# Rework of how the even rows of result 41 are recomputed, staged in `keep` and sent out in small DMAs

A Trainium2 kernel in Tile, reviewed for correctness before it was run.

## The reference

~~~python
import numpy as np
def setup_inputs():
    batch, n_heads, seq_t, seq_s, channels = 8, 12, 512, 512, 64
    return {
        "x": np.random.randn(batch, n_heads, seq_t, channels).astype(np.float32),
        "y": np.random.randn(batch, n_heads, seq_s, channels).astype(np.float32),
    }
def reference(x: np.ndarray, y: np.ndarray) -> np.ndarray:
    return np.einsum('bhtc,bhsc->bhts', x, y).astype(np.float32)
import numpy as _np_drawn
_drawn = setup_inputs
def setup_inputs():
    _np_drawn.random.seed(105514959)
    return _drawn()
~~~

## The kernel before

This version passed the check below.

~~~python
from contextlib import ExitStack
import concourse.bass as bass
import concourse.tile as tile
from concourse import bass_utils, mybir
from concourse._compat import with_exitstack
@with_exitstack
def kernel_body(
    ctx: ExitStack,
    tc: tile.TileContext,
    x: bass.AP,
    y: bass.AP,
    out: bass.AP,
):
    nc = tc.nc
    B, H, T, C = x.shape
    _, _, S, _ = y.shape
    P = 128
    G = 16
    Q = P // G
    R = T // Q
    NG = B * H // G
    NH = 2 * NG
    V = G // 4
    K = 8
    E = R // K
    D = 32
    SLOTS = 5
    TURNS = NH // 2
    SPLIT = V * NH - 2 * V + 1
    LEFT = 6
    N = (K - LEFT) * S
    GROUP = 4
    MANY = 4
    GROUPS = MANY * LEFT // GROUP
    BEHIND = {SPLIT: range(GROUPS // 2), SPLIT + 4: range(GROUPS // 2, GROUPS)}
    FEW = ((0, 4, 3), (5, 8, 4), (16, 24, 4))
    APART = Q
    TURN = 4 * V
    fp32 = mybir.dt.float32
    bf16 = mybir.dt.bfloat16
    u32 = mybir.dt.uint32
    COPY = mybir.ActivationFunctionType.Copy
    assert C == 2 * D and S == T and R == 2 * D and Q * V == D
    xv = x.rearrange("b h t c -> (b h t c)").rearrange("(g p n) -> g p n", p=P, n=R * C)
    yv = y.rearrange("b h t c -> (b h t c)").rearrange("(g p n) -> g p n", p=P, n=R * C)
    ov = out.rearrange("b h t s -> (b h t s)").rearrange(
        "(o u h q n) -> o h q u n", u=2, h=V, q=Q * E, n=K * S
    )
    sb = ctx.enter_context(tc.tile_pool(name="sb", bufs=1))
    ps = ctx.enter_context(tc.tile_pool(name="ps", bufs=1, space=bass.MemoryType.PSUM))
    slots = [sb.tile([P, K * S], fp32, name=f"slot{i}") for i in range(SLOTS)]
    keep = sb.tile([P, (NG - 1) * R * D + (2 * NG - 1) * R // 2 * D], u32, name="keep")
    xks = [
        keep[:, i * R * D:(i + 1) * R * D].bitcast(bf16).rearrange("p (r c) -> p r c", c=C)
        for i in range(NG - 1)
    ]
    y_places = [
        keep[:, (2 * (NG - 1) + i) * R // 2 * D:(2 * (NG - 1) + i + 1) * R // 2 * D]
        for i in range(2 * NG - 1)
    ]
    ybs = [y_places[:NG - 1], y_places[NG - 1:]]
    spare = sb.tile([P, 2, D], fp32, name="spare")
    xbs = [sb.tile([P, K * E * D], u32, name=f"xb{half}") for half in range(2)]
    xTs = [sb.tile([P, K * D * E], u32, name=f"xT{i}") for i in range(2)]
    yTs = [sb.tile([P, D * R // 2], u32, name=f"yT{i}") for i in range(2)]
    pms = [ps.tile([P, 4, S], fp32, name=f"pm{i}") for i in range(2)]
    engines = {"act": nc.scalar, "dve": nc.vector, "pool": nc.gpsimd, "pe": nc.tensor, "sp": nc.sync}
    sems, ticks, known, snaps, writer, readers = {}, {}, {e: {} for e in engines}, {}, {}, {}
    def need(name, points, known_by=None, held=None):
        best = {}
        for p, v in points:
            if known[name].get(p, 0) < v:
                best[p] = max(best.get(p, 0), v)
        for p, v in list(best.items()):
            if any(snaps[q, w].get(p, 0) >= v for q, w in best.items() if q != p):
                del best[p]
        if known_by is not None:
            assert all(p in dict(known_by) and v <= dict(known_by)[p] for p, v in best.items())
        for p, v in best.items():
            if held is not None:
                held.append((p, v))
            elif known_by is None:
                engines[name].wait_ge(sems[p], v)
            known[name][p] = v
            for q, w in snaps[p, v].items():
                known[name][q] = max(known[name].get(q, 0), w)
    lanes = {"act": ("act", *(f"ev{i}" for i in range(TURN))), "dve": ("dve", "tr0", "tr1")}
    def emit(name, make, reads=(), writes=(), dma=None, lane=None, known_by=None, held=None):
        points = [writer[r] for r in (*reads, *writes) if r in writer]
        points += [v for w in writes for v in readers.get(w, ())]
        if name == "pool" and name in ticks:
            points.append((name, ticks[name]))
        need(name, points, known_by, held)
        p, step = (lane or name, 1) if dma is None else (f"dma{dma}", 16)
        if p not in sems:
            sems[p] = tc.alloc_semaphore(p)
        if held is not None:
            held.append(make)
        elif make is not None:
            make().then_inc(sems[p], step)
        at = (p, ticks.get(p, 0) + step)
        ticks[p] = at[1]
        snaps[at] = {**known[name], p: at[1]}
        if dma is None:
            for q in lanes.get(name, (name,)):
                snaps[at][q] = ticks.get(q, 0)
        for r in reads:
            readers.setdefault(r, []).append(at)
        for w in writes:
            writer[w], readers[w] = at, []
    made_slots, loaded, held = [], {}, {}
    in_front = ["dve", "pool", "dve", "act"]
    def copy(name, dst, src, reads, writes):
        emit(
            name,
            lambda: nc.scalar.activation(dst, src, COPY)
            if name == "act"
            else engines[name].tensor_copy(dst, src),
            reads,
            writes,
        )
    def both(i):
        return [("slot", i, 0), ("slot", i, 1)]
    def slot():
        made_slots.append(len(made_slots) % SLOTS)
        return made_slots[-1]
    def load(n):
        i = loaded[n] = slot()
        emit(
            "sp",
            lambda: nc.sync.dma_start(slots[i], (yv if n % 2 else xv)[n // 2]),
            writes=both(i),
            dma=i,
        )
    def compress(n):
        i = loaded.pop(n)
        g = n // 2
        if n % 2 == 0:
            xk = g % (NG - 1)
            dst = xks[xk].rearrange("p r c -> p (r c)")
            copy("act", dst, slots[i], both(i), [("xk", xk)])
            return
        ys = slots[i].rearrange("p (r c) -> p r c", c=C)
        for half in range(2):
            b = g % (NG - 1 + half)
            yv2 = ybs[half][b].bitcast(bf16).rearrange("p (j c w) -> p j w c", j=R // 2, w=2)
            for ch in range(2):
                copy(
                    in_front[2 * half + ch],
                    yv2[ch * 64:(ch + 1) * 64],
                    ys[half * 64:(half + 1) * 64, :, ch * D:(ch + 1) * D].rearrange(
                        "p (j w) c -> p j w c", w=2
                    ),
                    both(i),
                    [("yb", half, b, ch)],
                )
    def mix(i, name, part):
        g, half = divmod(i, 2)
        ch, u = divmod(part, 2)
        lo = half * 64 + u * D
        xk = g % (NG - 1)
        xv2 = xbs[half].bitcast(bf16).rearrange("p (k e c u) -> p k e c u", k=K, e=E, u=2)
        copy(
            name,
            xv2[part * D:(part + 1) * D, :, :, :, u],
            xks[xk][lo:lo + D, :, ch * D:(ch + 1) * D].rearrange("p (e k) c -> p k e c", k=K),
            [("xk", xk)],
            [("xb", half, part)],
        )
    def transposes(i):
        g, half = divmod(i, 2)
        b = g % (NG - 1 + half)
        emit(
            "dve",
            lambda: nc.vector.transpose(
                xTs[half].rearrange("p (k r e) -> p k e r", k=K, e=E),
                xbs[half].rearrange("p (k e c) -> p k e c", k=K, e=E),
            ),
            [("xb", half, part) for part in range(4)],
            [("xT", half)],
        )
        emit(
            "dve",
            lambda: nc.vector.transpose(
                yTs[half].rearrange("p (r j) -> p j r", r=D),
                ybs[half][b].rearrange("p (j c) -> p j c", c=D),
            ),
            [("yb", half, b, ch) for ch in range(2)],
            [("yT", half)],
            lane=f"tr{half}",
        )
    def products(o, k):
        half, pm = o // V % 2, k // 4
        turn, at = divmod(2 * o + pm, TURN)
        emit("pe", None, [("xT", half), ("yT", half)], [("pm", pm)],
             known_by=[(f"ev{(at - 2) % TURN}", turn + 1), (f"tr{half}", turn + 1)])
    def four(j, pm):
        half, h = divmod(j, V)
        xT = xTs[half].bitcast(bf16).rearrange("p (k h m) -> p k h m", k=K, h=V)
        yT = yTs[half].bitcast(bf16)
        for b in range(4):
            last = nc.tensor.matmul(
                pms[pm][:, b, :], xT[:, 4 * pm + b, h, :], yT[:, h * S:(h + 1) * S],
                start=True, stop=True,
            )
        return last
    def all_products():
        with nc.tensor.Fori(1, TURNS + 1, 1) as t:
            for j in range(2 * V):
                if j % V == 0:
                    nc.tensor.wait_ge(sems[f"tr{j // V}"], t)
                for pm in range(2):
                    nc.tensor.wait_ge(sems[f"ev{(2 * j + pm - 2) % TURN}"], t)
                    four(j, pm).then_inc(sems["pe"], 1)
                for o in BEHIND:
                    if o % (2 * V) == j:
                        with nc.tensor.If(t == o // (2 * V) + 1):
                            for step in held[o]:
                                if callable(step):
                                    step().then_inc(sems["pe"], 1)
                                else:
                                    nc.tensor.wait_ge(sems[step[0]], step[1])
    kept = keep[:, :MANY * LEFT * S].bitcast(fp32)
    runs = kept.rearrange("p (j n) -> p j n", j=MANY)
    picked = keep[:, 3 * NG * R // 2 * D:].bitcast(bf16)[:, :MANY * LEFT * 96].rearrange(
        "p (j k m) -> p j k m", j=MANY, k=LEFT
    )
    places = [[("xk", i)] for i in range(NG - 1)]
    for i in range(0, NG - 1, 2):
        places.append([("yb", 0, b, ch) for b in (i, i + 1) if b < NG - 1 for ch in range(2)])
    def pick():
        half, h = divmod(SPLIT % (2 * V), V)
        xT = xTs[half].bitcast(bf16).rearrange("p (k h q u) -> p k h q u", k=K, h=V, u=2)
        under = [("yb", 1, b, ch) for b in range(NG - 3, NG - 1) for ch in range(2)]
        first = APART
        for lo, hi, many in FEW:
            rows = (hi - lo) * many
            emit(
                "dve",
                lambda: nc.vector.tensor_copy(
                    picked[:, :many, :, 4 * lo:4 * hi:4],
                    xT[:, K - LEFT:, h, first:first + rows, 0].rearrange("p k (j e) -> p j k e", j=many),
                ),
                [("xT", half)],
                [("picked", lo)] + (under if lo == 0 else []),
            )
            first += rows
    def pieces(o):
        half, h = divmod(SPLIT % (2 * V), V)
        yT = yTs[half].bitcast(bf16)
        held[o] = []
        for g in BEHIND[o]:
            pm = (g - BEHIND[o][0]) % 2
            def make(g=g, pm=pm):
                for b in range(GROUP):
                    j, k = divmod(g * GROUP + b, LEFT)
                    last = nc.tensor.matmul(
                        pms[pm][:96, b, :], picked[:, j, k, :], yT[:, h * S:(h + 1) * S],
                        start=True, stop=True,
                    )
                return last
            emit("pe", make, [("picked", lo) for lo, _, _ in FEW] + [("yT", half)], [("pm", pm)], held=held[o])
            copy(
                "act" if pm else "dve", kept[:96, g * GROUP * S:(g + 1) * GROUP * S],
                pms[pm].rearrange("p j s -> p (j s)")[:96],
                [("pm", pm)], places[g],
            )
        need("pe", [v for pm in range(2) for v in readers[("pm", pm)]], held=held[o])
    def send():
        dst = ov[SPLIT // V, SPLIT % V][:, 0, N:]
        first = APART
        for lo, hi, many in FEW:
            rows = (hi - lo) * many
            name = "pool" if lo else "sp"
            emit(
                name,
                lambda: engines[name].dma_start(
                    dst[first:first + rows].rearrange("(j e) n -> e j n", j=many),
                    runs[4 * lo:4 * hi - 3:4, :many],
                ),
                reads=[w for place in places for w in place],
                dma="side" if lo else "corner",
            )
            first += rows
    def store(o, s):
        i, h = divmod(o, V)
        to, src = ov[i, h], slots[s]
        parts = [(to, src)]
        if o == SPLIT:
            parts = [(to[:, 1], src[1::2]), (to[:, 0, :N], src[0::2, :N])]
            parts += [(to[i:APART:2, 0, N:], src[2 * i:2 * APART:4, N:]) for i in range(2)]
        for to, src in parts:
            emit("sp", lambda: nc.sync.dma_start(to, src), reads=both(s), dma=s)
    def result(o, s):
        for k in range(0, K, 4):
            pm = k // 4
            products(o, k)
            emit(
                "act",
                lambda: nc.scalar.activation(
                    slots[s][:, k * S:(k + 4) * S], pms[pm].rearrange("p j s -> p (j s)"), COPY
                ),
                [("pm", pm)],
                [("slot", s, pm)],
                lane=f"ev{(2 * o + pm) % TURN}",
            )
        store(o, s)
    def prepare(i):
        if i < NH:
            transposes(i)
        if i + 1 < NH:
            for part in range(4):
                mix(i + 1, "dve", part)
    with tc.tile_critical():
        for at in (TURN - 2, TURN - 1):
            sems[f"ev{at}"] = tc.alloc_semaphore(f"ev{at}")
            ticks[f"ev{at}"] = 1
            nc.scalar.sem_inc(sems[f"ev{at}"], 1)
        for g in range(SLOTS):
            load(g)
        emit(
            "pool",
            lambda: nc.gpsimd.dma_start(
                spare[0:17:4, :, :D // 2], xv[0, 0:5].rearrange("p (a b c) -> p a b c", a=2, c=D)[:, :, 0, :D // 2]
            ),
            writes=["spare"],
            dma="side",
        )
        for half, name in enumerate(("dve", "pool")):
            emit(
                name,
                lambda: engines[name].memset(xbs[half], 0.0),
                writes=[("xb", half, part) for part in range(4)],
            )
        front = []
        for n in range(2 * NG):
            if n == 11:
                result(3, slot())
            compress(n)
            mix(n // 4, "pool", n % 4)
            if n == 4:
                transposes(0)
            if n < 5:
                load(n + SLOTS)
            elif n in (6, 8):
                load(n // 2 + 7)
            elif n < 10:
                front.append(slot())
            if n > 7 and n < 11:
                result(n - 8, front[n - 8])
            if n == 9:
                transposes(1)
        prepare(2)
        for o in range(V, V * NH):
            result(o, slot())
            if o in BEHIND:
                pieces(o)
            if o == max(BEHIND):
                send()
            if o % V == V - 1:
                prepare(o // V + 2)
            if o == SPLIT - V - 1:
                pick()
        all_products()
        need("pool", [("dmaside", ticks["dmaside"])])
        need("dve", [("dmacorner", ticks["dmacorner"])])
        for i, name in enumerate(("dve", "dve", "dve", "dve", "act")):
            need(name, [(f"dma{i}", ticks[f"dma{i}"])])
_INS = ['x', 'y']
_OUTS = [((8, 12, 512, 512), 'float32')]
def kernel(**inputs):
    import numpy as _np
    import concourse.bacc as _bacc
    import concourse.tile as _tile
    from concourse import mybir as _mybir
    from concourse.bass_utils import run_bass_kernel_spmd as _run
    nc = _bacc.Bacc("TRN2", target_bir_lowering=False, num_devices=1)
    arrays, args = {}, []
    for name in _INS:
        a = _np.ascontiguousarray(inputs[name])
        if a.dtype.kind in "iu":
            a = a.astype(_np.int64)
        arrays[f"in_{name}_dram"] = a
        args.append(nc.dram_tensor(f"in_{name}_dram", a.shape, _mybir.dt.from_np(a.dtype), kind="ExternalInput").ap())
    for i, (shape, dtype) in enumerate(_OUTS):
        dt = _mybir.dt.from_np(_np.dtype(dtype))
        args.append(nc.dram_tensor(f"out_{i}_dram", shape, dt, kind="ExternalOutput").ap())
    with _tile.TileContext(nc) as tc:
        kernel_body(tc, *args)
    r = _run(nc, [arrays], core_ids=[0])
    got = tuple(r.results[0][f"out_{i}_dram"] for i in range(len(_OUTS)))
    return got[0]
~~~

## The change

For result `SPLIT` the slot store now carries only the `u=1` rows. All 64 `u=0` rows are recomputed from a packed stationary operand `picked` into 18 PSUM-bank-sized blocks, staged in the dead `xk` space as `kept`, and sent in five smaller DMAs from chosen partitions. Two of those DMAs go out on the Pool queue with a small dummy transfer, `step()`, between them. The dummy covers 5 partitions beside the 11 of each real transfer, so the second real transfer should start on the same DMA engine as the first.

~~~diff
--- before.py
+++ after.py
@@ -26,16 +26,14 @@
     D = 32
     SLOTS = 5
     TURNS = NH // 2
     SPLIT = V * NH - 2 * V + 1
-    LEFT = 6
-    N = (K - LEFT) * S
     GROUP = 4
-    MANY = 4
-    GROUPS = MANY * LEFT // GROUP
-    BEHIND = {SPLIT: range(GROUPS // 2), SPLIT + 4: range(GROUPS // 2, GROUPS)}
-    FEW = ((0, 4, 3), (5, 8, 4), (16, 24, 4))
-    APART = Q
+    MANY = 2
+    BANKS = MANY * K + 2
+    BEHIND = {SPLIT: range(3), SPLIT + 4: range(3, 5)}
+    APART = ((32, 4, 0), (33, 4, 8), (52, 11, 16), (53, 11, 38))
+    REST = 60
     TURN = 4 * V
     fp32 = mybir.dt.float32
     bf16 = mybir.dt.bfloat16
     u32 = mybir.dt.uint32
@@ -219,79 +217,96 @@
                                 if callable(step):
                                     step().then_inc(sems["pe"], 1)
                                 else:
                                     nc.tensor.wait_ge(sems[step[0]], step[1])
-    kept = keep[:, :MANY * LEFT * S].bitcast(fp32)
-    runs = kept.rearrange("p (j n) -> p j n", j=MANY)
-    picked = keep[:, 3 * NG * R // 2 * D:].bitcast(bf16)[:, :MANY * LEFT * 96].rearrange(
-        "p (j k m) -> p j k m", j=MANY, k=LEFT
-    )
-    places = [[("xk", i)] for i in range(NG - 1)]
-    for i in range(0, NG - 1, 2):
-        places.append([("yb", 0, b, ch) for b in (i, i + 1) if b < NG - 1 for ch in range(2)])
+    kept = keep[:, :BANKS * S].bitcast(fp32)
+    runs = kept[:, :MANY * K * S].rearrange("p (j n) -> p j n", j=MANY)
+    picked = keep[:, 3 * NG * R // 2 * D:].bitcast(bf16)[:, :BANKS * 96].rearrange("p (b m) -> p b m", b=BANKS)
     def pick():
         half, h = divmod(SPLIT % (2 * V), V)
-        xT = xTs[half].bitcast(bf16).rearrange("p (k h q u) -> p k h q u", k=K, h=V, u=2)
+        xT = xTs[half].bitcast(bf16).rearrange("p (k h q u) -> p k h q u", k=K, h=V, u=2)[:, :, h, :, 0]
         under = [("yb", 1, b, ch) for b in range(NG - 3, NG - 1) for ch in range(2)]
-        first = APART
-        for lo, hi, many in FEW:
-            rows = (hi - lo) * many
+        for at, (p, many, first) in enumerate(APART):
             emit(
                 "dve",
                 lambda: nc.vector.tensor_copy(
-                    picked[:, :many, :, 4 * lo:4 * hi:4],
-                    xT[:, K - LEFT:, h, first:first + rows, 0].rearrange("p k (j e) -> p j k e", j=many),
+                    picked[:, :MANY * K, p:p + 4 * many - 3:4].rearrange("p (j k) e -> p j k e", j=MANY),
+                    xT[:, :, first:first + MANY * many].rearrange("p k (j e) -> p j k e", j=MANY),
                 ),
                 [("xT", half)],
-                [("picked", lo)] + (under if lo == 0 else []),
-            )
-            first += rows
+                [("picked", at)] + (under if at == 0 else []),
+            )
+        emit(
+            "dve",
+            lambda: nc.vector.tensor_copy(
+                picked[:, MANY * K:, 32::4].rearrange("p b (r c) -> p b r c", c=4),
+                xT[:, :, REST:].rearrange("p (c b) r -> p b r c", b=2),
+            ),
+            [("xT", half)],
+            [("picked", len(APART))],
+        )
     def pieces(o):
         half, h = divmod(SPLIT % (2 * V), V)
         yT = yTs[half].bitcast(bf16)
         held[o] = []
         for g in BEHIND[o]:
             pm = (g - BEHIND[o][0]) % 2
-            def make(g=g, pm=pm):
-                for b in range(GROUP):
-                    j, k = divmod(g * GROUP + b, LEFT)
+            banks = range(g * GROUP, min(BANKS, (g + 1) * GROUP))
+            def make(banks=banks, pm=pm):
+                for b, bank in enumerate(banks):
                     last = nc.tensor.matmul(
-                        pms[pm][:96, b, :], picked[:, j, k, :], yT[:, h * S:(h + 1) * S],
+                        pms[pm][:96, b, :], picked[:, bank, :], yT[:, h * S:(h + 1) * S],
                         start=True, stop=True,
                     )
                 return last
-            emit("pe", make, [("picked", lo) for lo, _, _ in FEW] + [("yT", half)], [("pm", pm)], held=held[o])
+            emit(
+                "pe", make, [("picked", at) for at in range(len(APART) + 1)] + [("yT", half)],
+                [("pm", pm)], held=held[o],
+            )
             copy(
-                "act" if pm else "dve", kept[:96, g * GROUP * S:(g + 1) * GROUP * S],
-                pms[pm].rearrange("p j s -> p (j s)")[:96],
-                [("pm", pm)], places[g],
+                "act" if pm else "dve", kept[:96, banks[0] * S:(banks[-1] + 1) * S],
+                pms[pm].rearrange("p j s -> p (j s)")[:96, :len(banks) * S],
+                [("pm", pm)], [("xk", g)],
             )
         need("pe", [v for pm in range(2) for v in readers[("pm", pm)]], held=held[o])
+    def step(dma="side"):
+        emit(
+            "pool",
+            lambda: nc.gpsimd.dma_start(
+                spare[0:17:4, :, :D // 2], xv[0, 0:5].rearrange("p (a b c) -> p a b c", a=2, c=D)[:, :, 0, :D // 2]
+            ),
+            writes=["spare"],
+            dma=dma,
+        )
     def send():
-        dst = ov[SPLIT // V, SPLIT % V][:, 0, N:]
-        first = APART
-        for lo, hi, many in FEW:
-            rows = (hi - lo) * many
-            name = "pool" if lo else "sp"
+        dst = ov[SPLIT // V, SPLIT % V][:, 0]
+        for p, many, first in APART:
+            name = "sp" if many == 4 else "pool"
+            if first == APART[-1][2]:
+                step()
             emit(
                 name,
                 lambda: engines[name].dma_start(
-                    dst[first:first + rows].rearrange("(j e) n -> e j n", j=many),
-                    runs[4 * lo:4 * hi - 3:4, :many],
+                    dst[first:first + MANY * many].rearrange("(j e) n -> e j n", j=MANY),
+                    runs[p:p + 4 * many - 3:4],
                 ),
-                reads=[w for place in places for w in place],
-                dma="side" if lo else "corner",
-            )
-            first += rows
+                reads=[("xk", g) for g in range(NG - 1)],
+                dma="corner" if name == "sp" else "side",
+            )
+        emit(
+            "sp",
+            lambda: nc.sync.dma_start(
+                dst[REST:].rearrange("r (c n) -> (r c) n", c=4), kept[32:93:4, MANY * K * S:]
+            ),
+            reads=[("xk", g) for g in range(NG - 1)],
+            dma="corner",
+        )
     def store(o, s):
         i, h = divmod(o, V)
         to, src = ov[i, h], slots[s]
-        parts = [(to, src)]
         if o == SPLIT:
-            parts = [(to[:, 1], src[1::2]), (to[:, 0, :N], src[0::2, :N])]
-            parts += [(to[i:APART:2, 0, N:], src[2 * i:2 * APART:4, N:]) for i in range(2)]
-        for to, src in parts:
-            emit("sp", lambda: nc.sync.dma_start(to, src), reads=both(s), dma=s)
+            to, src = to[:, 1], src[1::2]
+        emit("sp", lambda: nc.sync.dma_start(to, src), reads=both(s), dma=s)
     def result(o, s):
         for k in range(0, K, 4):
             pm = k // 4
             products(o, k)
@@ -317,16 +332,9 @@
             ticks[f"ev{at}"] = 1
             nc.scalar.sem_inc(sems[f"ev{at}"], 1)
         for g in range(SLOTS):
             load(g)
-        emit(
-            "pool",
-            lambda: nc.gpsimd.dma_start(
-                spare[0:17:4, :, :D // 2], xv[0, 0:5].rearrange("p (a b c) -> p a b c", a=2, c=D)[:, :, 0, :D // 2]
-            ),
-            writes=["spare"],
-            dma="side",
-        )
+        step()
         for half, name in enumerate(("dve", "pool")):
             emit(
                 name,
                 lambda: engines[name].memset(xbs[half], 0.0),
~~~

## The check

The check is the build for the chip, then a run in the instruction-level simulator with its race detector on. The run must end, and the outputs must be finite and agree with the reference within bounds. The ways it can end:

A. it passes
B. a data race: two accesses to the same memory (SBUF, PSUM or DRAM) that nothing orders, a PSUM bank conflict among them
C. a semaphore race: a wait that different increments can meet, or an increment or clear that is not ordered with a wait and can change what the wait sees
D. deadlock or hang: instructions wait on each other for ever, whether the build finds the cycle, the simulator stops, or the run times out
E. NaN or inf turns up in an output or on the way
F. wrong values: finite, but they differ from the reference by more than the check allows
G. a read of memory that was never written or still holds another tile's data, or an access out of bounds
H. the build refuses the kernel: no space, an operand or instruction that the hardware rules do not allow, or a check of the builder such as low-precision accumulation
I. the chip stops the program with an error

## The review, before the run

Constants: NG=6, NH=12, V=4, K=8, S=512, SPLIT=41 (i=10, h=1, half 0), BANKS=18, BEHIND={41: 0..2, 45: 3..4}.

**Row coverage.** `APART` gives rows 0–7, 8–15, 16–37 and 38–59, and `REST` gives 60–63, so all 64 rows appear once. Bank `j*8+k`, partition `p+4e` holds row `first+j*many+e`, chunk k. The DMA's `"(j e) n -> e j n"` reads back the same order. The last slices are `52:93:4` and `53:94:4`, 11 partitions each and below 96.

**REST layout.** Bank 16+b, partition 32+4(4r+c) holds row 60+r, chunk 2c+b. `kept[32:93:4, MANY*K*S:]` is [16, 1024] and matches `"r (c n) -> (r c) n"`. Safe.

**`picked` storage.** It takes 18·96 bf16 = 864 u32 from offset 18432, which lies inside `yb[1][3]` (1024 u32). That block was written by `compress(7)` and last read by `transposes(7)`, issued after result 23; `pick()` runs after result 36. Unused columns hold old finite y values, and no DMA reads their output partitions. No NaN.

**`kept` storage.** It takes 9216 u32. Each full group is 2048 u32, exactly one `xk` block, so `[("xk", g)]` names the right bytes. The last mix reads are emitted after result 35, and `emit` orders the copies behind them.

**PSUM.** Groups alternate pm 0,1,0 and then 0,1. Group 4 writes and reads only two banks (`:len(banks) * S`). The closing `need("pe", …)` waits for the readers of both pms, so the `known_by` assertion for results 42 and 46 holds. The matmuls wait on all five `("picked", at)` writers. `xT[0]` and `yT[0]` are not rewritten after `transposes(10)`.

**PE counts.** The held blocks run at t=6, j=1 and j=5, in the order in which ticks were assigned. No new cycle: the DVE and ACT copies wait only on PE ticks already issued.

**Semaphore `dmacorner`.** Three SP DMAs take it to 48, and the only wait is for the total 48 at the end. Safe.

**Semaphore `dmaside`.** This deserves the least trust. The increments in program order are:
- the opening `step()`, to 16, which nothing waits on before the second `step()`;
- the (52, 11, 16) DMA in `send()`, to 32;
- the second `step()`, to 48;
- the (53, 11, 38) DMA, to 64.

The second `step()` has `writes=["spare"]`, and `writer["spare"]` is still `("dmaside", 16)`. No earlier `need` on Pool involves that point, and no snapshot carries it. `need` therefore emits `wait_ge(dmaside, 16)` on Pool.

That wait sits directly after the (52, …) DMA was issued on the same semaphore, with nothing having ordered the opening transfer's completion before that issue. Either DMA can supply the 16: the opening one, a mix of both, or the new one alone. The wait therefore does not prove that the first write of `spare` has landed.

The Trainium skill's page "DMA: Bandwidth & Descriptors" describes this case: two DMAs in flight on one semaphore let a wait for the first pass on the second's increments. It also says that sharing a queue does not order completions.

The old code issued `side` transfers too, but its only wait was for the full 48. Slot semaphores are always fully waited before their next load or result store; the old four-part store was waited as a total. This partial wait is new.

In simulated time the first transfer finished long before, so values would be right and nothing would hang. Only the race detector would object. The objection should name the semaphore; failing that, it could name the two unordered writes of `spare`. The kernel passes only if the detector treats Pool-queue DMAs as completing in issue order. `step(dma="side")` takes a semaphore name, but both calls use the default.

**Numerics.** Same bf16 operands and fp32 PSUM as before.

Chances: A 24%, B 8%, C 61%, D 1%, E 1%, F 2%, G 1%, H 2%, I 0%.

Forecast: C

## The result

The version failed with a semaphore race.

~~~text
SemaphoreRace: Pool (I-630) waits for semaphore $107 dmaside >= 16, which can be met by Pool (I-85) (incremented it to 16) and also by Pool (I-628) (incremented it to 32): on hardware the wait may pass after either.
~~~

## The repair

A later version passed the same check. Against the failing version:

~~~diff
--- before.py
+++ after.py
@@ -268,14 +268,14 @@
                 [("pm", pm)], [("xk", g)],
             )
         need("pe", [v for pm in range(2) for v in readers[("pm", pm)]], held=held[o])
-    def step(dma="side"):
+    def step():
         emit(
             "pool",
             lambda: nc.gpsimd.dma_start(
                 spare[0:17:4, :, :D // 2], xv[0, 0:5].rearrange("p (a b c) -> p a b c", a=2, c=D)[:, :, 0, :D // 2]
             ),
             writes=["spare"],
-            dma=dma,
+            dma="step",
         )
     def send():
         dst = ov[SPLIT // V, SPLIT % V][:, 0]
@@ -370,7 +370,7 @@
             if o == SPLIT - V - 1:
                 pick()
         all_products()
-        need("pool", [("dmaside", ticks["dmaside"])])
+        need("pool", [(p, ticks[p]) for p in ("dmaside", "dmastep")])
         need("dve", [("dmacorner", ticks["dmacorner"])])
         for i, name in enumerate(("dve", "dve", "dve", "dve", "act")):
             need(name, [(f"dma{i}", ticks[f"dma{i}"])])
~~~

## Which parts matter

Each of these was run through the same check:

- only the part of the repair at lines 278 to 278 (from `dma=dma,`) of the failing version: passed the check

## Why

**The fault.** Four Pool DMAs share the semaphore `dmaside`, and one wait in the middle of them asks for a partial count. The lines are these:

- `step(dma="side")` declares `writes=["spare"]` and is called twice: once at the start of the kernel and once inside `send()`.
- In `send()`, the transfers with `many` of 11 take `dma="corner" if name == "sp" else "side"`, so they also count on `dmaside`.
- The guard `if first == APART[-1][2]:` places the second `step()` between those two transfers.

**The order of events on Pool.**

1. The opening `step()` is issued. `emit` records `writer["spare"]` as `("dmaside", 16)`. Nothing waits on that point before step 3, so it is not in `known["pool"]` by then.
2. In `send()`, the transfer for `(52, 11, 16)` is issued. Its recorded point is `("dmaside", 32)`. It reads only `("xk", g)`, so its own waits do not involve `spare`.
3. The second `step()` is emitted. It writes `spare`, so `points` contains `("dmaside", 16)`. Since `known["pool"]` has nothing for `dmaside`, `need` emits `wait_ge` for 16.

At step 3 two transfers are outstanding as far as any wait shows, and each adds 16. Either one can lift the semaphore to 16, so the wait does not identify the opening transfer. That is the message: Pool (I-630) waits for `dmaside >= 16`, which I-85 (to 16) and I-628 (to 32) can both meet. By the program order above, I-85 is the opening `step()` and I-628 is the `(52, 11, 16)` transfer.

The version before the change also put three transfers on `dmaside`. However, it wrote `spare` only once, and its only wait was for the full 48 at the end. A wait for the full total needs every increment, so it is unambiguous. The change added a second writer of `spare` after an unrelated transfer on the same semaphore.

**The repair.** The line that matters is `dma="step",` in place of `dma=dma,`. That replacement alone passed the check. Both dummy transfers now count on `dmastep`, and the two result transfers keep `dmaside` to themselves. The wait before the second dummy becomes `dmastep >= 16`. Only the opening dummy can have incremented it by then, because the second dummy is issued after the wait. `dmaside` now ends at 32, and its only wait is for that total.

This cures the fault. The wait still exists and now proves that the first write of `spare` has landed before the second begins.

The rest of the repair is not needed for the check. Dropping the parameter from `def step(dma="side")` is tidying, because both calls use the default. The new `need("pool", [(p, ticks[p]) for p in ("dmaside", "dmastep")])` waits for the second dummy before the kernel ends; the partial run passed without it.

**What is not settled.** The runs do not show whether leaving the last dummy unwaited matters outside the check. Removing `writes=["spare"]` would also remove the ambiguous wait, but it would leave two writes of the same bytes unordered; that is not run.

## On a chip

The ambiguity is real on hardware: the Trainium skill's page "DMA: Bandwidth & Descriptors" states that two transfers in flight on one semaphore can let a wait for the first pass on the second's increments. In this kernel the code shows little to damage, because the wait protects only `spare`, which no instruction reads and into which both dummies copy the same source bytes. Wrong output is therefore not expected, but no chip run is shown.

## The review in hindsight

The review chose the right letter and named the wait, the semaphore and both transfers that can meet it. The deciding step was "`writer["spare"]` is still `("dmaside", 16)`", followed by checking that no earlier `need` on Pool had absorbed that point. From there the partial wait after the `(52, 11, 16)` transfer follows directly. It also noticed that `step(dma="side")` accepts a semaphore name while both calls use the default, which points at the repair.

One argument is weak: "In simulated time the first transfer finished long before, so values would be right". That timing is plausible but not shown. The firmer reason is in the code: `spare` appears only as the destination of `step()`, and both calls copy the same slice of `xv`, so the order of the two writes cannot change the output.

## What to carry to other kernels

When a change issues a transfer a second time, look up which semaphore its first issue counted on and what else has been issued on that semaphore since. A wait for a partial total, with a later transfer already in flight whose issue nothing ordered after the earlier one's completion, does not say which one landed; a wait for the sum of every transfer that can have counted on it by then shows that all of them landed. Give transfers that can be in flight together separate semaphores when one of them needs its own wait, one per in-flight transfer and not one per stream. In the repair the two dummies can share `dmastep` because the second is issued only after the wait for the first. Issuing both transfers from one queue does not stand in for that, since the skill's DMA page says a shared queue does not order completions.
